# A change to a kernel

A Trainium2 kernel in raw Bass. Each change is traced through the code before it is run; then its result is given, and at the end why.

## The inputs

From the reference program:

~~~python
D_MODEL = 2048
BATCH = 1
SEQ = 256
DEPTH = 1
HEAD_DIM = 64
N_HEADS_SWA = 16
N_KV_SWA = 2
N_HEADS_FOX = 16
WINDOW = 128
BLOCK = 128
D_FF = 5632
CONV_WIDTH = 3
EPS = 1e-6
D_SWA = N_HEADS_SWA * HEAD_DIM
D_KV_SWA = N_KV_SWA * HEAD_DIM
D_FOX = N_HEADS_FOX * HEAD_DIM
D_MIX = D_SWA + D_FOX
D_IN = D_SWA + 2 * D_KV_SWA + 3 * D_FOX + N_HEADS_FOX
HEAD_DIM_2 = 128
DIL_PATTERNS = ((128, 1), (512, 4), (2048, 16))
A_HEADS_PER_GROUP = 4
A_HEADS = A_HEADS_PER_GROUP * len(DIL_PATTERNS)
A_OUT = A_HEADS_PER_GROUP * HEAD_DIM_2
B_HEADS = 8
B_WIDTH = B_HEADS * HEAD_DIM_2
MOBA_BLOCK = 256
MOBA_TOPK = 3
MOBA_CHUNK = 32
N_HEADS_TOTAL = A_HEADS + B_HEADS
N_BUCKETS = 32
MAX_DISTANCE = 2048
D_FF_2 = 4 * D_MODEL
SCALE = HEAD_DIM_2 ** -0.5
A_QKV = 3 * A_HEADS * HEAD_DIM_2
B_QKV = 3 * B_WIDTH
IN_WIDTH = A_QKV + B_QKV + 2 * D_MODEL
_drawn_inputs = setup_inputs
def setup_inputs(seed=0):
    out = dict(first_inputs(seed))
    for name, value in second_inputs(seed + 1).items():
        if name != "x":
            out[name + "_2"] = value
    return out
def setup_inputs(seed=0):
    import zlib
    import numpy as np
    out = dict(_drawn_inputs(seed))
    spreads = {}
    factors = {'conv_b': 3.313,
     'g_mix_2': 8.0,
     'q_norm_a_2': 8.0,
     'k_norm_a_2': 8.0,
     'q_norm_b_2': 8.0,
     'k_norm_b_2': 8.0,
     'g_mlp_2': 4.324}
    for name, (base, spread) in spreads.items():
        noise = np.random.default_rng([zlib.crc32(name.encode()), seed]).standard_normal(out[name].shape)
        drawn = base * np.exp(spread * noise) if base else spread * noise
        out[name] = __import__('jax').numpy.asarray(drawn.astype(out[name].dtype))
    for name, factor in factors.items():
        out[name] = (out[name] * factor).astype(out[name].dtype)
    return out
~~~

## The kernel

This version passes the check below. Parts that the changes do not touch are left out, as marked.

~~~python
from contextlib import ExitStack
import numpy as np
import concourse.bass as bass
from concourse import mybir
F32 = mybir.dt.float32
F32R = mybir.dt.float32r
ALU = mybir.AluOpType
ACT = mybir.ActivationFunctionType
AX = mybir.AxisListType
P = 128
T = 256
D = 2048
KT = D // P
# ... lines 14 to 19 left out
N_FOX = 16
# ... lines 21 to 23 left out
CHUNKS1 = (14, 14, 16)
HD2 = 128
A_HEADS = 12
A_SLOTS = 4
# ... lines 28 to 42 left out
KPG = KT // KG
POINTS = 8
def in2_runs(s, kg, part):
    flat = (3 * s + part) * KT + kg * KPG
    out = []
    at = 0
    while at < KPG:
        row, col = divmod(flat + at, 15)
# ... lines 51 to 60 left out
def in2_due(it, s, q):
    at = POINTS * s + q
    out = [(n, it) for n, p in IN2_STEPS if p == at] if at < POINTS * HEADS_IT else []
    out += [(n, it - 1) for n, p in IN2_STEPS if it and p == at + POINTS * HEADS_IT]
    if it == 0:
        at = POINTS * s + q
# ... lines 67 to 71 left out
for _name, _n in (("pre_mix", KT), ("grp", KT), ("post_mix", KT), ("pre_ffn", KT), ("post_ffn", KT),
                  ("g_mix2", KT), ("g_mlp2", KT), ("qa", 1), ("ka", 1), ("qb", 1), ("kb", 1),
                  ("bf", 1), ("sinks", N_SWA), ("conv", 2 * F1T * 4)):
# ... lines 75 to 77 left out
CS = {}
_at = 0
for _name, _n in (("ident", P), ("ones", P), ("triu", P), ("causal", T), ("window", T),
                  ("dist", T), ("slope", N_SWA), ("pick", 8), ("mA", 1), ("cA", 1),
                  ("mB", 1), ("cB", 1), ("sgn", 1)):
    CS[_name] = _at
    _at += _n
N_CS = _at
class Stage:
    def __init__(self, name, iters, units, blocks, mtiles, prev):
        self.name, self.iters, self.units, self.blocks, self.mtiles = name, iters, units, blocks, mtiles
# ... lines 89 to 94 left out
        self.prev = prev
# ... lines 96 to 99 left out
        self.half = (blocks + 1) // 2
# ... lines 101 to 112 left out
    def bank(self, p):
        return (self.bank0 + p) % 2
    def splits(self, p):
        until = self.start[p] // self.blocks + AHEAD if p < self.nm - 1 else self.units - 1 + AHEAD
        before = self.start[p - 1] // self.blocks + AHEAD if p else AHEAD - 1
        return range(before + 1, until + 1)
def make_stages():
    out = []
    def add(*a):
# ... lines 122 to 135 left out
class Chain:
    def __init__(self, eng, sem, per, index):
        self.eng, self.sem, self.per, self.base, self.n = eng, sem, per, index * per, 0
    def __call__(self, ins):
        ins.then_inc(self.sem, 1)
        self.n += 1
        self.eng.wait_ge(self.sem, self.base + self.n)
    def end(self):
        assert self.n == self.per, (self.n, self.per)
def build(nc, dram, out):
    stages = make_stages()
    ST = {s.name: s for s in stages}
# ... lines 148 to 153 stand in the diff
        def sb(name, shape, dt=F32):
            return ctx.enter_context(nc.sbuf_tensor(name, shape, dt))
        def sem(name):
            return ctx.enter_context(nc.semaphore(name))
# ... lines 158 to 163 left out
        aS = sb("aS", [P, KT, 2 * T], F32R)
        pv = sb("pv", [P, N_PV])
        cs = sb("cs", [P, N_CS])
        tab = sb("tab", [P, A_HEADS + B_HEADS + N_DIST])
        heads = sb("heads", [P, 5 * 2 * T])
        vN = sb("vN", [P, 5, 2, P])
        vT = sb("vT", [P, T])
        tmp = sb("tmp", [P, 2, T])
        bias5 = sb("bias5", [P, 5, T])
        sq = sb("sq", [P, 2 * T])
        sq2 = sb("sq2", [P, T])
        upb = sb("upb", [P, 4, T])
        acc = sb("acc", [P, 2, T])
        rsb = sb("rsb", [P, 2, T])
        og = sb("og", [P, 2, T])
# ... lines 179 to 204 left out
        def in2_acc(g, h):
            return (G, (SB[2], SB[3]))[g % 2][h]
        def in2_scores(g):
            return SB[0] if g % 2 == 0 else SB[4]
# ... lines 209 to 217 stand in the diff
        cv = [heads[:, 4 * 258 + i * T:4 * 258 + (i + 1) * T] for i in range(4)]
        yflat = y[:, :, :].rearrange("p k t -> p (k t)")
        probs = [yflat[:, s * 384:(s + 1) * 384] for s in range(5)]
        probsT = [yflat[:, (5 + s) * 384:(6 + s) * 384] for s in range(5)]
        ident = cs[:, CS["ident"]:CS["ident"] + P]
        ones = cs[:, CS["ones"]:CS["ones"] + P]
        triu = cs[:, CS["triu"]:CS["triu"] + P]
        def cst(name, n=1):
            return cs[:, CS[name]:CS[name] + n]
# ... lines 227 to 232 left out
        SB = [ctx.enter_context(nc.psum_tensor(f"SB{i}", [P, 512], F32)) for i in range(5)]
        MB = ctx.enter_context(nc.psum_tensor("MB", [P, 512], F32))
        landed = [sem(f"landed{i}") for i in range(RAW_SLOTS)]
        landed8 = [sem(f"landed_in2_{i}") for i in range(8)]
        hi_done, lo_done = sem("hi_done"), sem("lo_done")
        unit_used = sem("unit_used")
        mt_done = sem("mt_done")
        tmp_done = sem("tmp_done")
        summed = sem("summed")
        ev_done = sem("ev_done")
        gains_in, const_in, masks_in = sem("gains_in"), sem("const_in"), sem("masks_in")
        x_in = [sem(f"x_in{j}") for j in range(4)]
        bias_in = [sem(f"bias_in{i}") for i in range(5)]
        prep = sem("prep")
        rows_in_sb, rows_out, rows_ps = sem("rows_in_sb"), sem("rows_out"), sem("rows_ps")
        bias_used = sem("bias_used")
        h_ready, h_hi = sem("h_ready"), sem("h_hi")
        a_ready, a_hi = sem("a_ready"), sem("a_hi")
        half_set = sem("half_set")
        nsq, nfold, nsum, nms, npow, nbc, ncopy = (
            sem(f"norm_{n}") for n in ("sq", "fold", "sum", "ms", "pow", "spread", "copied"))
        s_mm, s_nm, s_exp, s_rden, s_norm = (sem(f"att1_{n}") for n in ("scores", "maxima", "exps", "recips", "probs"))
        t_mm, t_copy, o_mm, o_sq, o_acc, og_done = (
            sem(f"att1_{n}") for n in ("turned", "copied", "outputs", "squares", "added", "gained"))
# ... lines 257 to 262 stand in the diff
        hn_sq, hn_mm, hn_ms, hn_pow, hn_done, hn_k = (
            sem(f"head_norm_{n}") for n in ("sq", "turned", "ms", "pow", "done", "keys"))
        y_step, sqy, sqa, yg = sem("y_step"), sem("y_squared"), sem("squares_added"), sem("y_gained")
        u_scaled, conv_step, gelu_done, u_used, u_done = (
            sem(f"hidden_{n}") for n in ("scaled", "conv", "gelu", "product", "copied"))
        r_done = sem("relu_squared")
        sig_done, mix_c, mixed_done = sem("sigmoid_done"), sem("gated"), sem("mixed_done")
        x_added, res_dve, x_done = (sem(f"x_{n}") for n in ("added", "residual", "done"))
        stored = sem("stored")
        NORM_BEFORE = {"up1_0": (3,), "in2": (5,)}
        NORM_IN = {"pre": 0, "up1_0": 4, "in2": 6, "up2_0": 7}
# ... lines 274 to 281 left out
        def tile_of(tensor, i):
            if isinstance(i, int):
                return tensor[:, i, :]
            return tensor[:, bass.ds(i, 1), :].rearrange("p a t -> p (a t)")
        SPLIT_LATER = ("mix2",)
        def splits_when(st, it, p, last):
            if last and (p == st.nm - 1 and st.name in SPLIT_LATER or p == 2 and st.name == "mix2"):
                return "later"
# ... lines 290 to 296 stand in the diff
            return aS if on_a else hS
        def is_wide(st, it):
            return st.wide and isinstance(it, int) and it == 0
        def accumulator(st, it, p):
            if st.name == "mix2" and p >= 2:
                return SB[p - 2]
            if st.name == "pre" and p == 2:
                return SB[2]
            if is_wide(st, it) and st.name == "up1_0":
                return (G[st.bank(0)], G[st.bank(1)], SB[2], SB[3])[p]
            if is_wide(st, it):
                return (G[st.bank(0)], SB[2], SB[3], G[st.bank(1)])[p]
            return G[st.bank(p)]
# ... lines 310 to 328 left out
        def product(eng, st, name, it):
# ... lines 330 to 337 left out
            eng.tensor_tensor(o, cv[p - 1], cv[p], ALU.mult).then_inc(u_used, 1)
# ... lines 339 to 342 left out
        def fold(eng, n, first, last):
            for i in range(first, last):
# ... lines 345 to 349 left out
                else:
                    h = 2 if i == 3 else 1
# ... lines 352 to 364 stand in the diff
            STEPS[_n] = [("X0", 1, 0), ("X1", 2, 0), ("F0", 2, 0), ("X2", 3, 0), ("F1", 3, 0), ("G0", 3, 0),
                         ("X3", 0, 1), ("F2", 0, 1), ("M1", 0, 1), ("F3", 1, 1), ("G2", 1, 1), ("M3", 2, 1)
                         ] if _n[2] == "1" else [("F0", 2, 0), ("F1", 3, 0), ("F2", 0, 1), ("F3", 1, 1)]
        STEPS["out1"] = [("Y0", 3, 0), ("Y1", 5, 0), ("Y2", 7, 0), ("Y3", 1, 1)]
        STEPS[f"dn1_{len(CHUNKS1) - 1}"] = [("Y0", 2, 0), ("Y1", 3, 0), ("Y2", 3, 0), ("Y3", 1, 1)]
# ... lines 370 to 374 left out
        def carried(engine, st, it, pos, step):
            if st.name in CARRIED and isinstance(it, int) and it == 0:
                source, steps = CARRIED[st.name]
                ST_NOW[engine] = source
# ... lines 379 to 384 stand in the diff
            def body(it, first, last):
                for p in range(st.nm):
                    for name, pos, wrap in steps:
                        if pos == p and (wrap == 0 or (wrap == 1 and not first) or (wrap == 2 and first)):
                            step(name, it - 1 if wrap == 1 else it)
# ... lines 390 to 392 left out
            if st.name == "up1_0":
                for it in range(2):
                    for p in range(st.nm):
                        for name in UP_FIRST[p] if it else ():
# ... lines 397 to 403 stand in the diff
                with eng.Fori(lo, n - 1) as it:
                    body(it, False, False)
# ... lines 406 to 412 left out
        def _(sp):
            def load(st, it, k, halves=(0, 1)):
                for half in halves:
# ... lines 416 to 420 left out
                    row = it * st.units + k
# ... lines 422 to 442 left out
            m0 = CS["causal"]
# ... lines 444 to 501 left out
        def _(pe):
            def mm(o, w, m, start, stop):
                return pe.matmul(o, w, m, start=start, stop=stop, skip_group_check=False)
# ... lines 505 to 507 left out
            def wide_start(st):
# ... lines 509 to 511 left out
                for kk, p in [(kk, p) for kk in range(together) for p in range(n)] + [
                        (kk, p) for p in range(n) for kk in range(together, KT)]:
                    if p == 0:
                        pe.wait_ge(h_ready, KT * FILL[st.name] + kk + 1)
                    act = input_of(st, 0)[:, kk, :]
                    slot = (st.ubase + p) % W_SLOTS
                    if kk in (0, st.half):
                        pe.wait_ge(lo_done, st.piece(0, p, 0 if kk == 0 else 1) + 1)
                    bank = accumulator(st, 0, p)
# ... lines 521 to 526 left out
                    else:
                        one = mm(bank[:, T:], l_w, act[:, 0:T], False, False)
                        mm(bank[:, :], h_w, act, False, True).then_inc(mt_done, 1)
                        if p:
                            one.then_inc(unit_used, 1)
            def mtile(st, it, p, last):
                if is_wide(st, it) and p < WIDE[st.name]:
                    if p == 0:
# ... lines 535 to 544 stand in the diff
                if st.name == "mix2":
                    f = g - 3 if not isinstance(it, int) or it else (f if p < 2 else 0)
                if st.name == "up1_0" and isinstance(it, int) and it == 1 and p < 2:
                    f = g - 3
                if st.name == "out2" and isinstance(it, int) and it == 0 and p < 2:
                    f = ST["out2"].g(0, 0) - 2
                if is_wide(st, it):
# ... lines 552 to 562 stand in the diff
                        (norm_sums if p == 0 else norm_spread)(NORM_IN[st.name])
                    if spreads and st.name == "up2_0" and kk == 0:
                        norm_sums(NORM_IN[st.name])
                    if spreads and st.name != "up1_0" and kk == (4 if st.wide else 13):
                        norm_spread(NORM_IN[st.name])
                    flat = st.start[p] + kk
                    k, within = flat // st.blocks, flat % st.blocks
                    slot = (st.ubase + k) % W_SLOTS
                    if within in (0, st.half):
                        pe.wait_ge(lo_done, st.piece(it, k, 0 if within == 0 else 1) + 1)
                    if p == 0 and st.name in FILL and FILL[st.name] is not None:
                        pe.wait_ge(h_ready, KT * FILL[st.name] + kk + 1)
                    if st.name[:2] == "dn" and p == 0:
                        pe.wait_ge(a_ready, A_BASE["up" + st.name[2:]] + kk + 1)
                    if kk == 0 and (st.name, p) in (("mix2", 2), ("mix2", 3)):
                        pe.wait_ge(a_ready, A_BASE["in2"] + A_SLOTS + B_HEADS - (2 if p == 2 else 0))
                    if st.name == "out1" and p < 2 and kk in (0, n - 1):
                        pe.wait_ge(a_ready, 14 if kk == 0 else 15 + p)
                    act = X[:, first_block + kk, :]
                    h_w, l_w = (w[:, slot, within * P:(within + 1) * P] for w in (whi, wlo))
                    if kk < n - 1:
                        one = mm(acc_bank[:, :], h_w, act, kk == 0, False)
                        mm(acc_bank[:, T:], l_w, act[:, 0:T], False, False)
                    else:
# ... lines 587 to 593 stand in the diff
                for it in range(st.iters):
                    for s in range(HEADS_IT):
                        h = 5 * it + s
                        g = st.g(it, s)
                        for kk in range(KT):
# ... lines 599 to 612 left out
                            if h == 0:
                                pe.wait_ge(h_ready, KT * FILL["in2"] + kk + 1)
                            o = kk % KPG * 3 * P
                            h_w, l_w = (w[:, slot, o:o + 3 * P] for w in (whi, wlo))
                            for half in range(2):
                                acc_bank = in2_acc(h, half)[:, 0:3 * P]
# ... lines 619 to 646 left out
            def norm_spread(n):
# ... lines 648 to 650 left out
                elif n:
                    pe.wait_ge(ncopy, COPIED[{3: 2, 5: 4, 7: 6}.get(n, n - 1)])
                for c in range(2):
                    end = mm(SB[1][:, c * P:(c + 1) * P], rs[:, c:c + 1].to_broadcast([P, P]), ident, True, True)
                end.then_inc(nbc, 1)
                if n in FILL_IN:
                    idle_work(FILL_IN[n][2])
# ... lines 658 to 665 stand in the diff
                for par_ in range(2):
# ... lines 667 to 675 stand in the diff
                    end = pe.transpose(bank[:, a * P:(a + 1) * P], pr[:, a * P:(a + 1) * P], ident)
                return end
            def step(name, it):
                if name[:4] == "sums":
                    norm_sums(int(name[4]))
# ... lines 681 to 694 stand in the diff
                elif name == "P3":
                    pe.wait_ge(lf_copy, 1)
                    mm(SB[4][:, 0:P], og[:, 0, 0:P], triu, True, True)
                    mm(SB[4][:, P:T], og[:, 0, 0:P], ones, True, False)
                    mm(SB[4][:, P:T], og[:, 0, P:T], triu, False, True).then_inc(c_mm, 1)
                elif name in ("S0", "S1") and ST_NOW[0] == "in1":
                    scores(int(name[1]), it)
                elif name == "V":
                    pe.wait_ge(ev_done, ST["in1"].g(it, 3) + 1)
                    pe.wait_ge(c_done, 1)
                    pe.wait_ge(v_copy, it + 1)
# ... lines 706 to 714 left out
                elif name in ("O0", "O1"):
# ... lines 716 to 718 left out
                    pe.wait_ge(v_copy, 1 if b == 0 else it + 2)
                    if w0(q):
                        pe.wait_ge(o_sq, q)
                    for par_ in range(2):
                        at = slice(64 * par_, 64 * par_ + 64)
# ... lines 724 to 727 left out
                elif name[0] == "B":
# ... lines 729 to 740 left out
                    for c in range(4):
                        bank, at = (SB[1], in2_scores(h))[c // 2], c % 2 * P
                        end = pe.transpose(bank[:, at:at + P], sq[:, c * P:(c + 1) * P], ident)
                    end.then_inc(hn_mm, 1)
                elif name[0] == "S":
                    s = int(name[1])
                    h = 5 * it + s
                    bank = in2_scores(h)
# ... lines 749 to 782 left out
        def _(act):
# ... lines 784 to 803 left out
            def splits(st, it, p, last):
                for v in st.splits(p):
                    if v < st.units:
                        split(st, it, v)
                    elif not last:
                        split(st, it + 1, v - st.units)
                    elif st.next:
                        split(st.next, 0, v - st.units)
# ... lines 812 to 830 left out
            def mtile(st, it, p, last):
# ... lines 832 to 845 left out
                if w0(g - 1):
                    act.wait_ge(ev_done, g - 1)
# ... lines 848 to 855 stand in the diff
                    act.activation(sq2[:, :], sq2[:, :], ACT.Exp).then_inc(z_c, 1)
                    act.wait_ge(z_c, 3)
                    act.activation(sq2[:, :], sq2[:, :], ACT.Ln, bias=1.0).then_inc(z_c, 1)
                if st.name == "mix2" and p < 2:
                    act.wait_ge(ev_done, g + 1)
                    act.activation(og[:, p, :], og[:, p, :], ACT.Sigmoid).then_inc(sig_done, 1)
# ... lines 862 to 872 left out
            def step(name, it):
                if name[:6] == "spread":
                    spread(int(name[6]))
                elif name[0] == "Y":
# ... lines 877 to 881 left out
                    else:
                        act.wait_ge(y_step, 3 * (m + 1) if stage == "out1" else m + (len(CHUNKS1) + 1) * KT + 1)
# ... lines 884 to 886 left out
                    act.activation(sq2[:, :], tile_of(x if stage == "out2" else y, m), ACT.Square).then_inc(sqy, 1)
                    if stage != "out2":
                        act.activation(tile_of(y, m), tile_of(y, m), ACT.Copy,
                                       scale=par("post_mix" if stage == "out1" else "post_ffn", m)).then_inc(yg, 1)
                elif name[0] == "H":
                    m = it * 4 + int(name[1])
                    act.wait_ge(x_added, m + 1)
                    act.activation(tile_of(aS, m)[:, 0:T], tile_of(x, m), ACT.Copy, scale=par("g_mlp2", m)).then_inc(h_hi, 1)
                elif name[0] == "F":
                    if ST_NOW[1][:3] == "up2":
                        p = int(name[1])
                        i = KT * int(ST_NOW[1][4]) + it * 4 + p
                        act.wait_ge(r_done, i + 1)
# ... lines 900 to 906 stand in the diff
                elif ST_NOW[1] == "in1" and name[0] == "S":
                    b = int(name[1])
# ... lines 909 to 918 left out
                elif ST_NOW[1] == "in1" and name[0] == "O":
                    b = int(name[1])
                    q = 2 * it + b
# ... lines 922 to 929 stand in the diff
                    i = 2 * sum(CHUNKS1[:c]) + it * 4 + p
                    act.wait_ge(conv_step, 3 * i + 3)
                    act.activation(cv[p], cv[p], ACT.Gelu_apprx_tanh).then_inc(gelu_done, 1)
                elif name[0] == "Q":
# ... lines 934 to 940 left out
                    for c in range(4):
                        half, part = c % 2, c // 2
# ... lines 943 to 950 left out
                elif name[0] == "B":
                    s = int(name[1])
                    act.wait_ge(hn_mm, 5 * it + s + 1)
                    act.activation(qk[s][:, T:], in2_scores(5 * it + s)[:, 0:T], ACT.Copy, scale=par("ka" if s < 3 else "kb")).then_inc(hn_k, 1)
# ... lines 955 to 1019 left out
        def _(dve):
# ... lines 1021 to 1036 left out
            def splits(st, it, p, last):
                for v in st.splits(p):
                    if v < st.units:
                        split(st, it, v)
                    elif not last:
                        split(st, it + 1, v - st.units)
                    elif st.next:
                        split(st.next, 0, v - st.units)
# ... lines 1045 to 1063 left out
            def mtile(st, it, p, last):
# ... lines 1065 to 1067 left out
                first = st.name in NORM_IN and isinstance(it, int) and it == 0
# ... lines 1069 to 1081 left out
                if st.name == "up1_0" and first and p == 1:
                    fold(dve, NORM_IN[st.name], 3, 5)
                if st.name == "up1_0" and first and p == 3:
                    norm(NORM_IN[st.name])
# ... lines 1086 to 1092 stand in the diff
                B = tmp[:, st.bank(p), :]
                dve.wait_ge(tmp_done, g + 1)
                def add_to(dest):
                    dve.tensor_tensor(dest, A, B, ALU.add).then_inc(ev_done, 1)
                def times_rms(dest):
# ... lines 1098 to 1100 left out
                    dve.tensor_tensor(dest, dest, rsb[:, 0, :], ALU.mult).then_inc(ev_done, 1)
                def scaled_to(dest):
                    dve.tensor_tensor(dest, A, B, ALU.add).then_inc(summed, 1)
# ... lines 1104 to 1107 left out
                if name == "pre":
                    if p < 2:
                        scaled_to((k_swa, vT[:, :])[p])
                    else:
# ... lines 1112 to 1115 left out
                        dve.tensor_scalar(z, z, par("bf"), None, ALU.add).then_inc(z_c, 1)
# ... lines 1117 to 1128 left out
                elif name == "out1":
                    half = og[:, p % 2, :]
# ... lines 1131 to 1146 left out
                elif name[:3] == "dn1":
# ... lines 1148 to 1151 left out
                    else:
# ... lines 1153 to 1155 left out
                        dve.tensor_tensor(tile_of(y, m), tile_of(y, m), og[:, p % 2, :], ALU.add).then_inc(y_step, 1)
                elif name == "mix2":
                    if p < 2:
                        scaled_to(og[:, p, :])
                    else:
# ... lines 1161 to 1167 left out
                        if p == 3:
                            dve.tensor_tensor(tile_of(y, it), sq[:, 0:T], sq[:, T:2 * T], ALU.add).then_inc(mixed_done, 1)
                elif name == "out2" or name[:3] == "dn2":
# ... lines 1171 to 1173 left out
                    dve.tensor_tensor(tile_of(x, m), tile_of(x, m), og[:, p % 2, :], ALU.add).then_inc(
                        x_done if name == last2 else x_added, 1)
                elif name[:3] == "up2":
                    scaled_to(ub[p][:, 0:T])
                    self_wait()
# ... lines 1179 to 1186 stand in the diff
            def step(name, it):
                st = ST_NOW[2]
                if name[:4] == "sums":
                    norm(int(name[4]))
                    if name == "sums1":
                        dve.memset(acc[:, 0, :], 0.0).then_inc(prep, 1)
                        dve.wait_ge(prep, 2)
                elif name[0] == "H":
                    m = it * 4 + int(name[1])
                    low_part(tile_of(aS, m), m, 4)
                elif name == "P2":
                    dve.wait_ge(lf_mm, 1)
# ... lines 1199 to 1205 stand in the diff
                        o = CS["slope"] + 8 * half
                        col = cs[:, o + it:o + it + 1] if isinstance(it, int) else cs[:, bass.ds(it + o, 1)]
                        end = dve.scalar_tensor_tensor(bias_swa[half], cst("dist", T), col, cst("window", T),
# ... lines 1209 to 1230 stand in the diff
                            k = 8 * s + it
                            ns = nsink[:, k:k + 1] if isinstance(k, int) else nsink[:, bass.ds(k, 1)]
                            end = dve.tensor_scalar(nm[:, s, :], mx[:, s, :], -1.0, ns, ALU.mult, ALU.min)
                        else:
                            end = dve.tensor_scalar(nm[:, s, :], mx[:, s, :], -1.0, None, ALU.mult)
                    end.then_inc(s_nm, 1)
                elif st == "in1" and name[0] == "E":
# ... lines 1238 to 1242 left out
                    if b == 0:
                        dve.tensor_tensor(dsum[:, ss, :], den[:, ss, :], esk[:, :, :], ALU.add).then_inc(pre_c, 1)
# ... lines 1245 to 1247 left out
                elif name in ("T0", "T1"):
                    b = int(name[1])
                    dve.wait_ge(t_mm, 2 * it + b + 1)
                    dve.tensor_copy(probsT[2 * b], SB[2 * b][:, 0:384])
                    dve.tensor_copy(probsT[2 * b + 1], SB[2 * b + 1][:, 0:384]).then_inc(t_copy, 1)
                elif name in ("O0", "O1"):
                    b = int(name[1])
# ... lines 1255 to 1265 stand in the diff
                elif name[0] == "F" and st[:3] == "up1":
                    p = int(name[1])
                    c0 = int(st[4])
                    first = 2 * sum(CHUNKS1[:c0])
                    i = first + it * 4 + p
# ... lines 1271 to 1281 left out
                elif name[0] == "F":
# ... lines 1283 to 1285 left out
                    dve.wait_ge(a_hi, ATTENTION_TILES + i + 1)
                    dve.tensor_tensor(dst[:, T:], cv[p], dst[:, 0:T].bitcast(F32), ALU.subtract).then_inc(a_ready, 1)
                elif name[0] == "Q":
# ... lines 1289 to 1291 left out
                    dve.tensor_scalar(ms5[:, s, :], ssq[:, s, :], 1.0 / HD2, EPS, ALU.mult, ALU.add).then_inc(hn_ms, 1)
                elif st == "in2" and name[0] == "R":
# ... lines 1294 to 1299 left out
                    for c in range(4):
                        half, part = c % 2, c // 2
# ... lines 1302 to 1304 left out
                elif name[0] == "B":
                    s = int(name[1])
                    dve.wait_ge(hn_mm, 5 * it + s + 1)
                    dve.tensor_scalar(qk[s][:, 0:T], SB[1][:, 0:T], gqs[:, 0:1] if s < 3 else gqs[:, 1:2], None,
                                      ALU.mult).then_inc(hn_done, 1)
                elif name[0] == "S":
                    s = int(name[1])
                    h = 5 * it + s
# ... lines 1313 to 1319 stand in the diff
                        dve.wait_ge(bias_used, h + 1)
                        src = mx[:, s, :]
                        if s == 2:
                            dve.tensor_reduce(mjoin[:, :], mx[:, 0:3, :].rearrange("p s n -> p n s"), AX.X, ALU.max).then_inc(join2, 1)
                            dve.wait_ge(join2, 2 * it + 1)
                            src = mjoin[:, :]
                        dve.tensor_scalar(nm[:, ss[0], :], src, -1.0, None, ALU.mult).then_inc(maxima2, 1)
                elif st == "in2" and name[0] == "D":
# ... lines 1328 to 1331 left out
                    if b == 0:
                        dve.tensor_reduce(dsum[:, 0, :], den[:, 0:3, :].rearrange("p s n -> p n s"), AX.X, ALU.add).then_inc(join2, 1)
# ... lines 1334 to 1433 left out
        def _(pool):
# ... lines 1435 to 1441 left out
            def step(name, it):
                st = ST_NOW[3]
                if name[0] == "Y":
# ... lines 1445 to 1451 left out
                    pool.tensor_tensor(acc[:, 0, :], acc[:, 0, :], sq2[:, :], ALU.add).then_inc(sqa, 1)
                elif name[0] == "X":
                    p = int(name[1])
                    first = 2 * sum(CHUNKS1[:int(st[4])])
# ... lines 1456 to 1461 left out
                    pool.tensor_tensor(ub[p][:, 2:2 + T], upb[:, p, :], rsb[:, 0, :],
                                       ALU.mult).then_inc(u_scaled, 1)
# ... lines 1464 to 1470 stand in the diff
                    n = NORM_IN[st.name]
                    power(n)
                ST_NOW[3] = st.name
                if st.name == "in2":
                    for h in range(st.iters * HEADS_IT):
# ... lines 1476 to 1485 left out
def constants():
    c = np.zeros((P, N_CS), np.float32)
    p = np.arange(P)
    row = p % 64
# ... lines 1490 to 1498 left out
    for half in range(2):
# ... lines 1500 to 1530 left out
def lay_out(a):
# ... lines 1532 to 1544 left out
    rows = np.concatenate([swa_tile(j) for j in range(8)] + [np.arange(o_k, D)])
    wo = w_out[rows]
    d["out1"] = as_units([cols(wo, m) for m in range(KT)], 16)
    at = 0
# ... lines 1549 to 1595 left out
~~~

## The check

Each version is built for the chip and then run in the instruction-level simulator with its race detector on. The run must end, and the outputs must be finite and agree with the reference within bounds. A version can fail by a data race, a semaphore race, a deadlock, NaN or inf, wrong values, a read of memory that it has not written, or a refusal by the build. The simulator fills memory that was never written with NaN and refuses most reads of bytes that still belong to an earlier tile.

## Change 1, to the kernel above

~~~diff
--- before.py
+++ after.py
@@ -148,6 +148,7 @@
     pv_d, cs_d = dram["pv"], dram["cs"]
     xT_d = dram["xT"].rearrange("(k p) t -> p k t", p=P)
     out_d = out.rearrange("(k p) t -> p k t", p=P)
+    forget_rows = nc.dram_tensor("forget_rows", [N_FOX, T], F32).ap()
     bias_rows = nc.dram_tensor("bias_rows", [A_HEADS + B_HEADS, N_DIST], F32).ap()
     ctx = ExitStack()
     with ctx:
@@ -209,9 +210,13 @@
         TURN_A = (0, 4, 1)
         def turn_bank(it, s):
             return SB[TURN_A[s]] if s < 3 else in2_scores(5 * it + s)
+        upbf = upb[:, :, :].rearrange("p a t -> p (a t)")
+        decay = [upbf[:, i * 384:(i + 1) * 384] for i in range(2)]
         def hb(i, n=T):
             return heads[:, i * T:i * T + n]
-        q_swa, q_fox, k_fox, k_swa, r_fox, l_fox, b_fox = (hb(i) for i in range(7))
+        q_swa, q_fox, k_fox, k_swa = (hb(i) for i in range(4))
+        b_fox = hb(6)
+        forget = hb(4, 2 * T)
         bias_swa = [hb(7), hb(8)]
         qk = [hb(2 * s, 2 * T) for s in range(5)]
         ub = [heads[:, i * 258:(i + 1) * 258] for i in range(4)]
@@ -257,6 +262,7 @@
         pos_done, v_mm, v_copy = sem("pos_done"), sem("v_turned"), sem("v_copied")
         smax_c, pre_c = sem("maxima_step"), sem("sink_added")
         z_c, lf_mm, lf_copy, c_mm, c_done = (sem(f"forget_{n}") for n in ("step", "turned", "copied", "summed", "ready"))
+        forget_out, forget_in = sem("forget_rows_out"), sem("forget_rows_in")
         maxima2, exps2, recips2, probs2, turned2, copied2, outputs2, join2 = (
             sem(f"att2_{n}") for n in ("maxima", "exps", "recips", "probs", "turned", "copied", "outputs", "join"))
         scores2 = sem("att2_scores")
@@ -290,7 +296,7 @@
             if isinstance(it, int) and it == 0 and (st.name, p) == ("out2", 0):
                 return "after"
             if isinstance(it, int) and it == 0 and (st.name, p) in (("out1", 0), ("out1", 1), ("out1", 2), ("mix2", 2)):
-                return "later" if (st.name, p) == ("out1", 0) else "after"
+                return "after"
             return "after" if is_wide(st, it) and p == WIDE[st.name] - 1 or st.name == "pre" and p else "before"
         def input_of(st, p):
             on_a = st.name == "out1" or st.name[:3] in ("dn1", "up2") or (st.name == "mix2" and p >= 2)
@@ -352,13 +358,13 @@
                     dst, src = y[:, 0:h, :], y[:, h:2 * h, :]
                 eng.tensor_tensor(dst, dst, src, ALU.add).then_inc(nfold, 1)
         STEPS = {
-            "in1": [("P1", 1, 2), ("P2", 2, 2), ("P3", 3, 2),
-                    ("S1", 0, 1), ("T0", 0, 1), ("E1", 0, 1), ("V", 1, 1), ("D1", 1, 1), ("O0", 1, 1),
-                    ("R0", 1, 0), ("S0", 2, 0), ("T1", 2, 1), ("E0", 2, 0), ("D0", 3, 0), ("R1", 3, 0),
+            "in1": [("R1", 0, 1), ("S1", 0, 1), ("T0", 0, 1), ("E1", 0, 1), ("V", 1, 1), ("D1", 1, 1), ("O0", 1, 1),
+                    ("R0", 1, 0), ("S0", 2, 0), ("T1", 2, 1), ("E0", 2, 0), ("D0", 3, 0),
                     ("O1", 3, 1)],
         }
         CARRIED = {
-            "out1": ("in1", {0: ("S1", "T0", "E1", "V"), 0.5: ("D1", "O0"), 1: ("sums1", "T1"), 1.5: ("spread1", "O1"),
+            "in1": ("in1", {1: ("P1",), 1.5: ("P2",), 2.5: ("P3",)}),
+            "out1": ("in1", {0: ("R1", "S1", "T0", "E1", "V"), 0.5: ("O0", "D1"), 1: ("sums1", "T1"), 1.5: ("spread1", "O1"),
                              2: ("sums2",), 2.5: ("spread2",)}),
             "mix2": ("in2", {0: ("Q4",), 0.5: ("R4", "T3"), 1: ("O3", "B4"), 1.5: ("S4", "D4"), 2: ("T4",), 2.5: ("O4",)})}
         for _n in [s.name for s in stages if s.name.startswith("up")]:
@@ -379,6 +385,14 @@
                 for name in steps.get(pos, ()):
                     step(name, ST[source].iters - 1)
                 ST_NOW[engine] = st.name
+        BLOCKS = {
+            ("out1", 0): ((0, 0, 4), "carried", (0, 4, 7), (1, 0, 6), (0, 7, 8)),
+            ("out1", 1): ((1, 6, 7), "carried", (2, 0, 4), (1, 7, 8)),
+            ("out1", 2): ((2, 4, 6), "carried", (2, 6, 8))}
+        for _c, _n in enumerate(CHUNKS1):
+            BLOCKS[f"dn1_{_c}", 0] = ((0, 0, _n - 1), (1, 0, 6), (0, _n - 1, _n))
+            BLOCKS[f"dn1_{_c}", 1] = ((1, 6, _n),)
+        UNIT_FROM = {("out1", 2): 4, **{(f"dn1_{c}", 1): 6 for c in range(len(CHUNKS1))}}
         def run_stage(eng, st, step, mtile, carry=True):
             steps = STEPS.get(st.name, [])
             wraps = any(w == 1 for _, _, w in steps)
@@ -397,7 +411,7 @@
                             step(name[:2], int(name[3]))
                         mtile(st, it, p, False)
                 lo = 2
-            elif wraps or n == 1 or st.name == "mix2":
+            elif wraps or n == 1 or st.name == "mix2" or st.name[:3] == "dn1":
                 body(0, True, n == 1)
                 lo = 1
             if n - 1 > lo:
@@ -535,10 +549,19 @@
                         wide_start(st)
                     return
                 carried(0, st, it, p, step)
+                first = isinstance(it, int) and it == 0
+                n = st.mtiles[p]
+                half = "carried"
+                for part in BLOCKS.get((st.name, p) if first else None, ((p, 0, n // 2), half, (p, n // 2, n))):
+                    if part == half:
+                        carried(0, st, it, p + 0.5, step)
+                    else:
+                        q, a, b = part
+                        if a == 0:
+                            bank_free(st, it, q)
+                        blocks(st, it, q, a, b)
+            def bank_free(st, it, p):
                 g = st.g(it, p)
-                acc_bank = accumulator(st, it, p)
-                X = input_of(st, p)
-                first_block = {("out1", 1): 8, ("mix2", 3): A_SLOTS}.get((st.name, p % 2 if st.name == "out1" else p), 0)
                 f = g - 1
                 if st.name == "pre" and p == 2:
                     f = 0
@@ -552,11 +575,15 @@
                     f = st.g(0, 0)
                 if w0(f):
                     pe.wait_ge(ev_done, f)
+            def blocks(st, it, p, a, b):
+                acc_bank = accumulator(st, it, p)
+                X = input_of(st, p)
+                first_block = {("out1", 1): 8, ("mix2", 3): A_SLOTS}.get((st.name, p % 2 if st.name == "out1" else p), 0)
                 n = st.mtiles[p]
+                first = isinstance(it, int) and it == 0
+                free_at = UNIT_FROM.get((st.name, p) if first else None, 0)
                 spreads = st.name in NORM_IN and isinstance(it, int) and it == 0 and p == (3 if st.wide else 2)
-                for kk in range(n):
-                    if kk == n // 2:
-                        carried(0, st, it, p + 0.5, step)
+                for kk in range(a, b):
                     if st.name == "pre" and p == 2 and kk == 8:
                         norm_sums(NORM_IN["pre"])
                     if st.name == "up1_0" and isinstance(it, int) and it == 1 and (p, kk) in ((0, 4), (1, 1)):
@@ -587,7 +614,7 @@
                         one = mm(acc_bank[:, T:], l_w, act[:, 0:T], False, False)
                         end = mm(acc_bank[:, :], h_w, act, False, True)
                         end.then_inc(mt_done, 1)
-                    if within == 0 and (st.prev or k):
+                    if (kk == free_at if free_at else within == 0) and (st.prev or k):
                         one.then_inc(unit_used, 1)
             in2_turned = [0]
             def in2_stage(st):
@@ -658,8 +685,6 @@
             def scores(b, it):
                 q = 2 * it + b
                 pe.wait_ge(ev_done, ST["in1"].g(it, 0 if b == 0 else 2) + 1)
-                if b == 1:
-                    pe.wait_ge(pos_done, q + 1)
                 if w0(q - 1):
                     pe.wait_ge(t_copy, q - 1)
                 qt, kt = (q_swa, k_swa) if b == 0 else (q_fox, k_fox)
@@ -667,9 +692,7 @@
                     at = slice(64 * par_, 64 * par_ + 64)
                     bank = SB[2 * b + par_]
                     for o, qs, nk in ((bank[:, 0:P], slice(0, P), P), (bank[:, P:P + T], slice(P, T), T)):
-                        end = mm(o, qt[at, qs], kt[at, 0:nk], True, b == 0)
-                        if b == 1:
-                            end = mm(o, l_fox[at, qs], r_fox[at, 0:nk], False, True)
+                        end = mm(o, qt[at, qs], kt[at, 0:nk], True, True)
                 end.then_inc(s_mm, 1)
             def turn(bank, pr):
                 for a in range(3):
@@ -681,14 +704,13 @@
                 elif name[:6] == "spread":
                     norm_spread(int(name[6]))
                 elif name == "P1":
-                    pe.wait_ge(rows_in_sb, 1)
                     pe.wait_ge(ev_done, ST["pre"].g(0, 1) + 1)
                     for c in range(2):
-                        end = pe.transpose(SB[4][:, c * P:(c + 1) * P], vT[:, c * P:(c + 1) * P], ident)
+                        end = pe.transpose(MB[:, c * P:(c + 1) * P], vT[:, c * P:(c + 1) * P], ident)
                     end.then_inc(v_mm, 1)
                 elif name == "P2":
                     pe.wait_ge(z_c, 6)
-                    pe.wait_ge(v_copy, 1)
+                    pe.wait_ge(rows_in_sb, 1)
                     for c in range(2):
                         end = pe.transpose(SB[4][:, c * P:(c + 1) * P], sq[:, T + c * P:T + (c + 1) * P], ident)
                     end.then_inc(lf_mm, 1)
@@ -848,8 +870,6 @@
                 scale = HD1 ** -0.5 if st.name == "in1" and p < 2 else 1.0
                 act.activation(tmp[:, st.bank(p), :], accumulator(st, it, p)[:, T:], ACT.Copy, scale=scale).then_inc(tmp_done, 1)
                 if when == "after":
-                    if (st.name, p) == ("out1", 1):
-                        splits(st, it, 0, last)
                     splits(st, it, p, last)
                 if st.name == "pre" and p == 2:
                     act.wait_ge(z_c, 2)
@@ -900,7 +920,7 @@
                         act.activation(tile_of(hS, it * 4 + p)[:, 0:T], cv[p], ACT.Copy).then_inc(a_hi, 1)
                 elif name == "P1":
                     act.wait_ge(v_mm, 1)
-                    act.activation(vN[:, 0, :, :].rearrange("p a b -> p (a b)"), SB[4][:, 0:T], ACT.Copy).then_inc(v_copy, 1)
+                    act.activation(vN[:, 0, :, :].rearrange("p a b -> p (a b)"), MB[:, 0:T], ACT.Copy).then_inc(v_copy, 1)
                 elif name == "V":
                     act.wait_ge(v_mm, it + 2)
                     act.activation(vN[:, 1, :, :].rearrange("p a b -> p (a b)"), SB[4][:, 0:T], ACT.Copy).then_inc(v_copy, 1)
@@ -922,8 +942,8 @@
                     act.wait_ge(og_done, q + 1)
                     if w0(q):
                         act.wait_ge(o_acc, q)
+                    act.activation(tile_of(aS, 8 * b + it)[:, 0:T], og[:, b, :], ACT.Copy).then_inc(a_hi, 1)
                     act.activation(sq2[:, :], MB[:, 0:T], ACT.Square).then_inc(o_sq, 1)
-                    act.activation(tile_of(aS, 8 * b + it)[:, 0:T], og[:, b, :], ACT.Copy).then_inc(a_hi, 1)
                 elif name[0] == "G":
                     p = int(name[1])
                     c = int(ST_NOW[1][4])
@@ -1086,7 +1106,8 @@
                 if when == "after":
                     if (st.name, p) == ("out1", 1):
                         splits(st, it, 0, last)
-                    splits(st, it, p, last)
+                    if (st.name, p) != ("out1", 0):
+                        splits(st, it, p, last)
             def read_out(st, it, p):
                 g = st.g(it, p)
                 A = accumulator(st, it, p)[:, 0:T]
@@ -1179,8 +1200,8 @@
                     dve.scalar_tensor_tensor(cv[p], ub[p][:, 0:T], 0.0, ub[p][:, 0:T], ALU.max, ALU.mult).then_inc(r_done, 1)
             def carry_waits(i):
                 dve.memset(carrier[:, i:i + 1], 0.0)
-            def logits(s, mask, bank):
-                for n, o, m in ((0, slice(0, P), mask[:, P:T]), (1, slice(P, P + T), mask[:, 0:T])):
+            def logits(s, masks, bank):
+                for n, o, m in ((0, slice(0, P), masks[0]), (1, slice(P, P + T), masks[1])):
                     end = dve.tensor_tensor_reduce(probs[s][:, o], bank[:, o], m, 1.0, LOWEST, ALU.add, ALU.max,
                                                    mx[:, s, n:n + 1])
                 return end
@@ -1199,7 +1220,6 @@
                     dve.tensor_copy(og[:, 0, :], SB[4][:, 0:T]).then_inc(lf_copy, 1)
                 elif name == "P3":
                     dve.wait_ge(c_mm, 1)
-                    dve.tensor_scalar(l_fox, SB[4][:, 0:T], cst("mA"), cst("cA"), ALU.mult, ALU.add)
                     dve.tensor_scalar(b_fox, SB[4][:, 0:T], cst("mB"), cst("cB"), ALU.mult, ALU.add).then_inc(c_done, 1)
                 elif st == "in1" and name == "R0":
                     for half in range(2):
@@ -1209,22 +1229,24 @@
                                                        ALU.mult, ALU.add)
                     end.then_inc(pos_done, 1)
                 elif st == "in1" and name == "R1":
-                    o = CS["pick"]
-                    col = cs[:, o + it:o + it + 1] if isinstance(it, int) else cs[:, bass.ds(it + o, 1)]
-                    if isinstance(it, int) and it == 0:
-                        dve.wait_ge(c_done, 1)
-                    dve.tensor_scalar(r_fox, b_fox, col, None, ALU.mult).then_inc(pos_done, 1)
+                    dve.wait_ge(forget_in, 16 * it + 16)
+                    for par_ in range(2):
+                        row = forget[:, par_ * T:(par_ + 1) * T]
+                        dve.tensor_tensor(decay[par_][:, 0:P], cst("causal", T)[:, P:T], row[:, 0:P], ALU.add)
+                        end = dve.tensor_tensor(decay[par_][:, P:P + T], cst("causal", T), row, ALU.add)
+                    end.then_inc(pos_done, 1)
                 elif st == "in1" and name[0] == "S":
                     b = int(name[1])
                     q = 2 * it + b
                     dve.wait_ge(s_mm, q + 1)
-                    if b == 0:
-                        dve.wait_ge(pos_done, q + 1)
+                    dve.wait_ge(pos_done, q + 1)
                     carry_waits(b)
-                    m0, m1 = bias_swa if b == 0 else (cst("causal", T), cst("causal", T))
                     c = Chain(dve, smax_c, 1, q)
-                    logits(2 * b, m0, SB[2 * b])
-                    c(logits(2 * b + 1, m1, SB[2 * b + 1]))
+                    for par_ in range(2):
+                        m = bias_swa[par_] if b == 0 else decay[par_]
+                        parts = (m[:, P:T], m[:, 0:T]) if b == 0 else (m[:, 0:P], m[:, P:P + T])
+                        end = logits(2 * b + par_, parts, SB[2 * b + par_])
+                    c(end)
                     c.end()
                     for s in (2 * b, 2 * b + 1):
                         if b == 0:
@@ -1255,11 +1277,11 @@
                     q = 2 * it + b
                     dve.wait_ge(o_mm, q + 1)
                     dve.tensor_scalar(og[:, b, :], MB[:, 0:T], par("grp", 8 * b + it), None, ALU.mult).then_inc(og_done, 1)
-                    dve.wait_ge(o_sq, q + 1)
-                    dve.tensor_tensor(acc[:, b, :], acc[:, b, :], sq2[:, :], ALU.add).then_inc(o_acc, 1)
                     dve.wait_ge(a_hi, q + 1)
                     dst = tile_of(aS, 8 * b + it)
                     dve.tensor_tensor(dst[:, T:], og[:, b, :], dst[:, 0:T].bitcast(F32), ALU.subtract).then_inc(a_ready, 1)
+                    dve.wait_ge(o_sq, q + 1)
+                    dve.tensor_tensor(acc[:, b, :], acc[:, b, :], sq2[:, :], ALU.add).then_inc(o_acc, 1)
                 elif name[0] == "M":
                     if last_product(st, name, it):
                         product(dve, st, name, it)
@@ -1313,7 +1335,7 @@
                     dve.wait_ge(scores2, h + 1)
                     dve.wait_ge(bias_in[s], 16 * it + 16)
                     carry_waits(s)
-                    logits(s, bias5[:, s, ::-1], in2_scores(h)).then_inc(bias_used, 1)
+                    logits(s, (bias5[:, s, ::-1][:, P:T], bias5[:, s, ::-1][:, 0:T]), in2_scores(h)).then_inc(bias_used, 1)
                     if s >= 2:
                         b, ss = GROUP["A" if s == 2 else str(s)]
                         q = 3 * it + b
@@ -1464,7 +1486,18 @@
                 elif name[0] == "M":
                     if not last_product(st, name, it):
                         product(pool, st, name, it)
+            def forget_bands(iters):
+                pool.wait_ge(c_done, 1)
+                pool.dma_start(forget_rows, b_fox[0:N_FOX, :]).then_inc(forget_out, 16)
+                pool.wait_ge(forget_out, 16)
+                for it in range(iters):
+                    if it:
+                        pool.wait_ge(pos_done, 2 * it)
+                    rows = bass.AP(forget_rows.tensor, 2 * it * T, [[0, P], [1, 2 * T]])
+                    pool.dma_start(forget, rows).then_inc(forget_in, 16)
             for st in stages:
+                if st.name == "in1":
+                    forget_bands(st.iters)
                 for n in (1, 2) if st.name == "out1" else NORM_BEFORE.get(st.name, ()):
                     power(n)
                 if st.name in NORM_IN:
~~~

### Trace

1. The diff in order:
   - DRAM `forget_rows` [16, 256] is added.
   - `decay` is added as two 384-column views of `upb`. `forget` is heads columns 1024 to 1535, and `r_fox` and `l_fox` go.
   - Semaphores `forget_out` and `forget_in` are added.
   - (out1, 0) splits "after" instead of "later".
   - P1, P2 and P3 become carried steps of in1 at 1, 1.5 and 2.5. R1 wraps to the next trip. The carried O0 and D1 swap.
   - `BLOCKS` and `UNIT_FROM` are added, and dn1 gets a static first trip.
   - PE `mtile` is cut into `bank_free` and `blocks`, and `unit_used` moves.
   - Scores lose the l_fox/r_fox matmul and the `pos_done` wait.
   - P1 moves from SB[4] to MB, with its waits exchanged.
   - ACT drops its extra out1 split and DVE keeps it. The O step is reordered on ACT and DVE.
   - `logits` takes two masks, R1 builds `decay`, and Pool gains `forget_bands`.

2. Heads layout. `hb(4, 2*T)` is 1024..1535, `b_fox` is 1536..1791 and bias_swa is 1792..2303; the tensor has 2560 columns. `decay` takes 768 of the 1024 columns of `upb`. The printed user of `upb` is the up1 step X, long after the last S1. No overlap is live.

3. Does Pool read `b_fox` before it is written? `pool.wait_ge(c_done, 1)` precedes the store, and DVE P3 increments `c_done` on the instruction that writes `b_fox`. The DRAM store must reach `forget_out` 16 before the first band is read, which is the completion wait that the Trainium skill's DMA page requires. Band `it` starts at 512*it; at it=7 it covers 3584..4095 of 4096 elements. Source and destination are both [128, 512], and only the source has a zero step. In bounds and ordered.

4. Can a band overwrite one still in use, or can increments mix? The `pos_done` order on DVE is R0(0)=1, R1(0)=2, R0(1)=3, R1(1)=4, since R1(it-1) sits at p=0 and R0(it) at p=1. Band 1 waits for 2, which is R1(0) finished; band 7 waits for 14, R1(6). R1(it) waits `forget_in` 16*it+16, and band it+1 is issued only after R1(it), so one increment of 16 is in flight at a time. R1(7) runs in out1's carried list after band 7, and Pool's `power(1)` comes after that. No cycle.

5. Is `decay` safe between R1 and S1 on one engine? S1 waits `pos_done >= q+1 = 2*it+2`, R1(it)'s own increment on its last write, so the read after write is fenced. The next R1 follows the Chain wait on the last `logits` of S1. For b=0 the wait is 2*it+1, R0(it).

6. Are the mask halves right? Queries 0..127 take causal[:, P:T] plus keys 0..127; queries 128..255 take causal[:, 0:T] plus all keys. These match the old pair (mask[:, P:T], mask[:, 0:T]), and the reversed in2 bias is sliced the same way. The old logit had a query-side and a key-side term; the new one has only a key row. A term constant over keys cancels in a softmax without a sink, and the sink code stands only under b==0. What remains is whether rows 0..15 of `b_fox` are the key terms of heads 0..15 in order. The lines of `constants` and `lay_out` that fix this are left out; the diff leaves them alone. No printed line contradicts it.

7. Does P1 in MB race? PE's `O0` waits `v_copy` 1 before writing MB, so ACT's copy out has ended. `rows_in_sb` moved to P2, now the first of these steps to write SB[4]. P2's old `v_copy` wait guarded P1's copy out of SB[4], which no longer happens there. V waits `c_done` before it writes SB[4] again, after DVE P3's read. PE's P3 waits `lf_copy` from P2 at 1.5, earlier on every engine's list. Earlier MB uses in left-out lines cannot be checked.

8. Scores: each half is now one matmul with start and stop. The `pos_done` wait guarded only r_fox, which has gone. Bank reuse still waits `t_copy`.

9. O reorder. ACT waits `og_done` q+1 and `o_acc` q, then writes `a_hi`, then squares MB into `sq2`. DVE waits `a_hi`, writes the low part, then waits `o_sq` and adds. PE's next write of MB waits `o_sq`, which follows `og_done`, so both readers have finished. DVE's next write of `og[:, b, :]` follows its `a_hi` wait. Counts stay the same.

10. out1 on PE: blocks (0,0-3), D1/O0 group, (0,4-6), (1,0-5), (0,7); then (1,6), carried, (2,0-3), (1,7); then (2,4-7). Every block occurs once. Tile 1 waits `ev_done` g-1, which covers through in1's last tile and not tile 0, so no self-wait. Block (0,7) waits `a_ready` 15, after O0 has been issued; (1,7) waits 16, after O1. Block (2,0) reuses tile 0's bank after `ev_done` covers tile 0, which DVE can reach because (0,7) has already raised `mt_done`. The two open groups are in different G banks, so `first_mm` cannot clear the other's bits.

11. Is a weight slot released too soon? With 16 blocks per unit, tiles 0 and 1 share unit 0 and tile 2 starts unit 1. Releasing at (2,0) would precede (1,7)'s read of unit 0; `UNIT_FROM` 4 moves the release to (2,4), after it. In dn1 the release at (1,6) follows (0,n-1). Both close.

12. Can (2,0-3) wait on a split that itself waits for tile 1? DVE's `splits(st, it, 0, last)` runs after tile 1 and yields unit 0+AHEAD. Were AHEAD 1, that would be unit 1 and a cycle; with 2 or more, in1 has already split unit 1. AHEAD's value is left out, so no deadlock follows from the printed lines. ACT splits that unit once, after tile 0, and DVE once, after tile 1, so nothing is doubled.

13. dn1: (1,0-5) reads activation blocks whose `a_ready` waits were taken in tile 0's blocks. Six blocks stay below the half (7 or 8 if units hold n blocks), so only the first piece of unit 1 is needed, and dn1 splits "before" read-out. The static trip 0 plus lo=1 covers each trip once.

14. Weighing: no certain fault was found. The riskiest new access is Pool's rewriting of `forget`, closed by `pool.wait_ge(pos_done, 2 * it)` together with `forget_in`. Among what stays open are the row layout of `b_fox` (wrong values) and AHEAD (deadlock), both in left-out lines. The forecast is that the kernel passes.

Verdict before the run: it passes the check (chance of passing: 77 in 100).

### Result

The version passed the check. It also gave the right result on a Trainium2 chip.

## Why change 1 passed

A near version deadlocked:

~~~text
DeadlockException: Deadlock detected!
simulate(): machine quiescent with 21 timeline(s) still parked — deadlock:
  Core 0: ACT waits for PE, PE waits for ACT.
  The program has branches, so an instruction said to be still to come may never run.
  Core 0: ACT is stuck at I-15593 (EventSemaphore, just before kernel.py:824): unit_used (Sem114) is 267 and must be >= 268. PE I-8932 (Matmult, kernel.py:518) would 
~~~

From that version to this one:

~~~diff
--- before.py
+++ after.py
@@ -615,5 +615,5 @@
                         end = mm(acc_bank[:, :], h_w, act, False, True)
                         end.then_inc(mt_done, 1)
-                    if kk == free_at and (flat - free_at) % st.blocks == 0 and (st.prev or k):
+                    if (kk == free_at if free_at else within == 0) and (st.prev or k):
                         one.then_inc(unit_used, 1)
             in2_turned = [0]
~~~

The place most easily broken is the count of `unit_used`, which PE raises once for each weight unit entered after the very first and which ACT waits on. The new block order moves some releases. In out1's first trip tile 2 opens unit 1 at flat block 16, but (2,0-3) is issued before (1,7), which still reads unit 0. So `UNIT_FROM` delays that release to block 4. In dn1 the release moves from (1,0) to (1,6), after (0,n-1).

All other tiles that go through `blocks` must still release wherever a unit begins, even in mid-tile. `(kk == free_at if free_at else within == 0)` keeps that old rule.

The near version tested `kk == free_at and (flat - free_at) % st.blocks == 0`. With `free_at` 0 this demands `kk == 0`, so a unit that begins inside a tile adds nothing. For out1's delayed release both forms agree: 20 - 4 = 16, and 16 % 16 = 0. For dn1's they agree if a unit holds n blocks.

The message fits: `unit_used` is 267 and must be >= 268, and ACT and PE wait for each other. The short count is printed. The stage that lost the increment is not named, and the message is cut off. That ACT stood in its weight split is likely, since those lines are left out. The rule comes from the code.

The trace in hindsight. The forecast was right. One clause is false: step 8 says that the dropped `pos_done` wait guarded only r_fox, but before the change it also ordered PE's read of `l_fox` after DVE's P3, since R1 at it=0 waited `c_done`. Both tensors have gone, so nothing follows from it. Step 11 came nearest: it showed why the release moves to (2,4) in out1 and (1,6) in dn1. It never tested `else within == 0`, the branch for every other tile, which the near version had narrowed to units that begin with a tile. The good outcome was therefore only partly earned.

Step 12 rested on the left-out value of AHEAD, and the result settles that no deadlock arises there. Step 6 rested on the left-out row layout of `b_fox`; the right result in the simulator and on the chip settles it for these inputs. Step 7 left earlier uses of MB open, and the race detector reported none. Step 13 assumed that a dn1 unit holds n blocks.

To carry over. When a semaphore release is moved for a few tiles by a new condition, count the increments of all the other tiles under it too, especially units that begin inside a tile.
